# A change to a kernel

A Trainium2 kernel in Tile. Each change is traced through the code before it is run; then its result is given, and at the end why.

## The inputs

From the reference program:

~~~python
D_MODEL = 1024
BATCH = 1
SEQ = 1024
DEPTH = 1
GRID_W = 64
CTX_LEN = 256
HEAD_DIM = 64
A_HEADS = 4
A_KV_HEADS = 2
A_WIDTH = A_HEADS * HEAD_DIM
A_KV_WIDTH = A_KV_HEADS * HEAD_DIM
HY_WIDTH = 256
HY_ORDER = 2
HY_IN = (HY_ORDER + 1) * HY_WIDTH
HY_BANDS = 16
HY_EMB_DIM = 1 + 2 * HY_BANDS
HY_HIDDEN = 64
HY_FILTER_CH = 2 * HY_ORDER * HY_WIDTH
HY_FAST_DECAY = 0.3
HY_SLOW_DECAY = 1.5
HY_TARGET = 1e-2
D_HEADS = 4
D_VALUE_DIM = 2 * HEAD_DIM
D_WIDTH = D_HEADS * D_VALUE_DIM
D_QK_WIDTH = D_HEADS * 2 * HEAD_DIM
MIX_WIDTH = A_WIDTH + HY_WIDTH + D_WIDTH
IN_SPLITS = (A_WIDTH, A_WIDTH + A_KV_WIDTH, A_WIDTH + 2 * A_KV_WIDTH, A_WIDTH + 2 * A_KV_WIDTH + HY_IN, A_WIDTH + 2 * A_KV_WIDTH + HY_IN + D_QK_WIDTH, A_WIDTH + 2 * A_KV_WIDTH + HY_IN + 2 * D_QK_WIDTH)
IN_WIDTH = A_WIDTH + 2 * A_KV_WIDTH + HY_IN + 2 * D_QK_WIDTH + D_WIDTH
D_FF = 2816
ROPE_THETA = 10000.0
Q_BLOCK = 128
EPS = 1e-6
BLK = 128
NEG_INF = -1e30
SWA_WINDOW = 128
A_Q_HEADS = 4
def setup_inputs(seed=0):
    out = dict(first_inputs(seed))
    for name, value in second_inputs(seed + 1).items():
        if name != "x":
            out[name + "_2"] = value
    return out
def setup_inputs(seed=0):
    import zlib
    import numpy as np
    out = dict(_drawn_inputs(seed))
    spreads = {}
    factors = {'norm1_g': 7.293,
     'norm2_g': 5.349,
     'qn_a': 8.0,
     'kn_a': 8.0,
     'qn_d': 8.0,
     'kn_d': 8.0,
     'lam_q1': 8.0,
     'lam_k1': 8.0,
     'lam_q2': 8.0,
     'lam_k2': 8.0,
     'hy_conv_b': 3.788,
     'hy_fb3': 4.727,
     'hy_freq': 8.0,
     'g_out': 5.864,
     'ffn_conv_b': 8.0,
     'sinks_2': 64.0,
     'rel_bias_2': 7.745,
     'mla_q_norm_2': 8.0,
     'mla_kv_norm_2': 8.0,
     'b_route_group_2': 27.206,
     'b_route_expert_2': 21.636}
    for name, (base, spread) in spreads.items():
        noise = np.random.default_rng([zlib.crc32(name.encode()), seed]).standard_normal(out[name].shape)
        drawn = base * np.exp(spread * noise) if base else spread * noise
        out[name] = jnp.asarray(drawn.astype(out[name].dtype))
    for name, factor in factors.items():
        out[name] = (out[name] * factor).astype(out[name].dtype)
    return out
~~~

## The kernel

This version passes the check below. Parts that the changes do not touch are left out, as marked.

~~~python
import math
from contextlib import ExitStack
from functools import partial
import numpy as np
import concourse.bass as bass
import concourse.tile as tile
from concourse import mybir
from concourse._compat import with_exitstack
F32 = mybir.dt.float32
F32R = mybir.dt.float32r
I32 = mybir.dt.int32
AF = mybir.ActivationFunctionType
OP = mybir.AluOpType
AX = mybir.AxisListType
PSUM = bass.MemoryType.PSUM
DRAM = bass.MemoryType.DRAM
D = 1024
T = 1024
# ... lines 19 to 26 left out
class Kern:
    def __init__(self, ctx, tc, A):
# ... lines 29 to 31 left out
        self.dram = ctx.enter_context(tc.tile_pool(name="scr", bufs=1, space=DRAM))
# ... lines 33 to 60 left out
    def rows(self, p, first, last):
        o, (e, n) = ROWS[first][0], ROWS[last]
        rp = self.A["rowpack"]
        self.row = p.tile([128, e + n - o], F32, name="rows", bufs=1)
        self.nc.sync.dma_start(self.row, bass.AP(tensor=rp.tensor, offset=rp.offset + o, ap=[[0, 128], [1, e + n - o]]))
        self.row0 = o
# ... lines 67 to 74 left out
    def layer_norm(self, p, out, x, gb, parts=1, work=None, apply="svg"):
# ... lines 76 to 89 left out
        nc.scalar.activation(rs, mv[:, 1:2], AF.Sqrt, bias=self.bias(1e-5), scale=1.0 if work is None else 1.0 / D)
        nc.vector.reciprocal(rs, rs)
        if apply == "svg":
            nc.vector.tensor_scalar(nm, mv[:, 0:1], rs, -1.0, op0=OP.mult, op1=OP.mult)
            nc.scalar.activation(out, x, AF.Identity, bias=nm, scale=rs)
# ... lines 95 to 150 left out
class Rms:
# ... lines 152 to 165 left out
    def finish(self, width, eps=EPS):
# ... lines 167 to 169 left out
        k.nc.scalar.activation(r, self.ps[:, 0:self.n], AF.Sqrt, bias=k.bias(eps), scale=1.0 / width)
# ... lines 171 to 194 left out
def project_1(k):
# ... lines 196 to 202 left out
    with ExitStack() as es:
        hp = es.enter_context(tc.tile_pool(reuse_waits="tile", name="hT", bufs=1))
# ... lines 205 to 208 left out
        right = lambda e, name, bufs: e.enter_context(tc.tile_pool(reuse_waits="tile", name=name, bufs=bufs, side="right"))
        F = Filters(k, Fs)
        hyp, wp, mp = right(fs, "hyp1", 2), right(fs, "hyw", 2), right(fs, "fmat", 4)
        with tc.tile_pool(reuse_waits="tile", name="n1", bufs=1) as p, \
                tc.tile_pool(reuse_waits="tile", name="n1p", bufs=2, space=PSUM) as np_:
# ... lines 214 to 217 left out
            def moments(h):
                R.append(Rms(k, p, np_, 512, f"x{h}"))
                hs = slice(h * 512, (h + 1) * 512)
                acc = p.tile([128, 512], F32, name="xacc", bufs=1)
                for c in range(0, 8, 2):
                    xt = hp.tile([128, 2, 512], F32, name="hl", bufs=8)
                    x.tiles[h].append(xt)
                    nc.sync.dma_start(xt, A["xT"][c * 128:(c + 2) * 128, hs].rearrange("(c p) t -> p c t", p=128))
                    sq = p.tile([128, 2, 512], F32, name="xsq", bufs=2)
                    nc.scalar.activation(sq, xt, AF.Square)
# ... lines 228 to 237 left out
            for h in range(2):
                rs = R[h].spread(0, 4)
                hs = slice(h * 512, (h + 1) * 512)
                for c in range(8):
                    z = p.tile([128, 512], F32, name="xz", bufs=3)
                    if c % 2 == 0:
                        hl.tiles[h].append(hp.tile([128, 2, 512], F32R, name="hl", bufs=8))
                    modulate(k, x[:, c, hs], rs, k.a1[:, c, 0:1], k.sh1[:, c, 0:1], hh[:, c, hs], hl[:, c, hs], z,
                             "vg"[c % 2])
        def mixed(chs, g=None, ns=()):
            ns = list(ns)
            for ch in chs:
                for _ in project_hyena(k, ch, hh, hl, wp, hyp, pp):
                    for _ in range(ns.pop(0) if ns else 0):
# ... lines 252 to 278 left out
        vps = [es.enter_context(tc.tile_pool(reuse_waits="tile", name="vsp", bufs=2))]
# ... lines 280 to 282 left out
        mp = qs.enter_context(tc.tile_pool(reuse_waits="tile", name="p1m", bufs=1, space=PSUM, side="right"))
# ... lines 284 to 286 left out
        k.rows(tb, "qn_a", "kn_d")
# ... lines 288 to 298 left out
        def qk(ps, parts, t):
# ... lines 300 to 307 left out
            nc.vector.reduce_sum(st[:, :H], v3(sq), axis=AX.X)
            nc.scalar.activation(st[:, :H], st[:, :H], AF.Sqrt, bias=k.bias(EPS), scale=1.0 / 64)
# ... lines 310 to 357 left out
        def flush(lead):
            while len(waiting) > lead:
                waiting.pop(0)()
        def block(c0, n, tiles, fn, sub=lambda t: 0, w=None):
            wps.append(wps.pop(0))
            wh, wl = w or weights(wps[0], c0, n)
            for t in tiles:
# ... lines 365 to 370 left out
                if f:
                    waiting.append(f)
# ... lines 373 to 394 left out
        vps.append(es.enter_context(tc.tile_pool(reuse_waits="tile", name="vsq", bufs=4)))
# ... lines 396 to 420 left out
def project_hyena(k, ch, hh, hl, wp, p, pp):
    nc = k.nc
    wh = wp.tile([128, 8, 128], F32R, name="hywh")
    wl = wp.tile([128, 8, 128], F32R, name="hywl")
    raw = wp.tile([128, 8, 128], F32, name="hyraw", bufs=1)
# ... lines 426 to 441 left out
    nc.scalar.activation(o, u[:, 1:T + 1], AF.Identity, bias=k.cl("hy_conv_b", ch), scale=w(1))
# ... lines 443 to 458 left out
class Filters:
# ... lines 460 to 471 left out
    def network(self):
        k, p = self.k, self.p
        nc, A = k.nc, k.A
        with k.tc.tile_pool(reuse_waits="tile", name="fnet", bufs=2) as q:
# ... lines 476 to 487 left out
            for layer in range(2):
                for i in range(2):
                    x = q.tile([128, 512], F32, name="fx")
                    for e in range(2):
# ... lines 492 to 498 left out
                        nc.scalar.activation(x[es], ps[:64], AF.Identity, bias=hc[:64, layer:layer + 1],
                                             scale=hc[:64, 2:3])
# ... lines 501 to 510 left out
        nc.scalar.dma_start(self.dl, bass.AP(tensor=a.tensor, offset=a.offset, ap=[[0, 128], [1, 256]]))
    def taps(self, order):
# ... lines 513 to 518 left out
        if order == 0:
            self.ep = self.es.enter_context(k.tc.tile_pool(reuse_waits="tile", name="filE", bufs=1))
        self.E = [[self.ep.tile([128, 4, 2, 256], F32R, name=f"E{i}{x}", bufs=1) for x in "hl"] for i in range(2)]
        for n in range(4):
            sd = []
            for d in range(2):
                ps = pp.tile([128, 512], F32, name="fps")
                dc = p.tile([128, 2, 256], F32, name="dc")
                for e in range(2):
# ... lines 528 to 531 left out
                    nc.scalar.activation(dc[:, e], self.dl, AF.Exp,
                                         scale=self.tcol[:, kind * 4 + n:kind * 4 + n + 1])
# ... lines 534 to 544 left out
                sd.append(s)
            for (eh, el), op in zip(self.E, (OP.add, OP.subtract)):
# ... lines 547 to 561 left out
    def fetch(self, mps, n):
        for _ in range(n):
            kk = self.at % 8
            for i in range(2):
                m = mps[(2 * self.at + i) % len(mps)].tile([128, 2, 4, 128], F32R, name="fm")
                self.k.nc.gpsimd.dma_start(m, self.k.A["dfs"][kk, i].rearrange("p (s n c) -> p s n c", s=2, n=4))
                self.mats.append(m)
            self.at += 1
    def spectra(self, order, mps):
        k, p, pp = self.k, self.p, self.pp
        nc = k.nc
        (Ph, Pl), (Qh, Ql) = self.E
        for kk in range(8):
# ... lines 575 to 578 left out
            for i, (eh, el, e) in enumerate(((Ph, Pl, par), (Qh, Ql, 1 - par))):
                m = self.mats.pop(0)
# ... lines 581 to 585 left out
            for slot in range(3):
                t = p.tile([128, 2, 256], F32, name="dc")[:, 0]
                nc.scalar.activation(t, ps[:, 0:256], AF.Copy, scale=self.kc[:, kk, 2 * slot:2 * slot + 1])
# ... lines 589 to 605 left out
    def load(self, p, names, after=None):
# ... lines 607 to 617 left out
def _hyena(k, H, es):
# ... lines 619 to 621 left out
    mp = es.enter_context(tc.tile_pool(reuse_waits="tile", name="hdft2", bufs=1))
# ... lines 623 to 629 left out
    for order in range(2):
# ... lines 631 to 639 left out
        for c in range(2):
# ... lines 641 to 645 left out
            eo.append((te, to))
# ... lines 647 to 656 left out
        for kk in range(8):
# ... lines 658 to 678 left out
            Y.append((yh, yl))
# ... lines 680 to 682 left out
        for c in range(2):
            cs = slice(c * 128, (c + 1) * 128)
            sb = []
            for sym in range(2):
                ps = pp.tile([128, 512], F32, name="iv")
                ch = []
                for kk in range(8):
# ... lines 690 to 692 left out
                    ch.append((Y[kk][0][:, i, cs], Y[kk][1][:, i, cs], m[0][:, j], m[1][:, j]))
                k.mm3(ps, ch)
                t = p.tile([128, 512], F32, name="ivs")
                nc.scalar.activation(t, ps, AF.Copy, scale=k.rn[:, order * 2 + c:order * 2 + c + 1])
                sb.append(t)
# ... lines 698 to 703 left out
            nxt.append(o)
# ... lines 705 to 710 left out
def attention_1(k, later):
# ... lines 712 to 714 left out
    with ExitStack() as es:
# ... lines 716 to 723 left out
        k.rows(cp, "lam_q1", "lam_k2")
        def factor():
            lam = cp.tile([128, 2], F32, name="lam")
            lt = cp.tile([128, 64], F32, name="lt")
            for i in range(2):
                nc.vector.tensor_mul(lt, k.rw(f"lam_q{i + 1}"), k.rw(f"lam_k{i + 1}"))
                nc.vector.reduce_sum(lam[:, i:i + 1], lt, axis=AX.X)
# ... lines 731 to 735 left out
        def keys(i):
            kh = kp.tile([128, S_], F32R, name="kh")
            kl = kp.tile([128, S_], F32R, name="kl")
            for s, t in ((0, kh), (64, kl)):
                a = k.kT[i, s:s + 64]
                nc.gpsimd.dma_start(t, bass.AP(tensor=a.tensor, offset=a.offset, ap=[[0, 2], [S_, 64], [1, S_]]))
# ... lines 742 to 746 left out
        def soft(q, kh, kl, qb, name):
# ... lines 748 to 750 left out
            for i, (c0, n) in enumerate(((1024, 256), (0, 1024))):
# ... lines 752 to 756 left out
                nc.vector.reduce_max(m[:, i:i + 1], s, axis=AX.X, negate=True)
                S.append((c0, n, s))
# ... lines 759 to 774 left out
        def norm_row(ls, rows):
            ps = yp.tile([128, 512], F32, name="yps")
            for i, l in enumerate(ls):
                nc.vector.reciprocal(l, l)
                nc.tensor.matmul(ps[:rows, 256 + i * 128:256 + (i + 1) * 128], l.to_broadcast([128, rows]), k.ident,
                                 start=True, stop=True)
            r = p.tile([128, 256], F32, name="rl")
            nc.scalar.copy(r[:rows], ps[:rows, 256:512])
            return ps, r
        def pv_a(h, pair, v, PT, ls):
# ... lines 785 to 792 left out
            y = p.tile([128, 256], F32, name="yo")
            nc.vector.tensor_mul(y[:64], ps[:64, 256:512], r[:64])
            nc.sync.dma_start(k.yT[h * 64:(h + 1) * 64, pair * 256:(pair + 1) * 256], y[:64])
        def pv_d(h, pair, v, PT, ls):
# ... lines 797 to 803 left out
            y = p.tile([128, 256], F32, name="yo")
# ... lines 805 to 811 left out
        def score_d(qk, nlam, qb):
# ... lines 813 to 817 left out
            nc.scalar.activation(P1[:, 0:768], P1[:, 0:768], AF.Copy, scale=s)
# ... lines 819 to 821 left out
        def pairs():
            for g in range(2):
# ... lines 824 to 826 left out
                for h in (2 * g, 2 * g + 1):
                    q = queries(h)
                    for pair in range(4):
                        if h == 1 and pair == 0:
                            later(last[0])
                        yield partial(score_a, q, kh, kl), partial(pv_a, h, pair, v), pair
            nlam = factor()
            for h in range(4):
# ... lines 835 to 839 left out
                for pair in range(4):
                    yield partial(score_d, qk, nlam), partial(pv_d, h, pair, (vh, vl)), pair
        ahead(p, pairs(), turn, lambda pair: (NK, "a"), 2)
def modulation_2(k, p, pp, bank, b0, b1, load, queue):
# ... lines 844 to 856 left out
    for b in range(b0, b1):
        acc = p.tile([128, 256], F32, name="m2acc", bufs=2)
        for c in range(8):
# ... lines 860 to 870 left out
            if c == 5 and done:
                turn(*done.pop())
            if c % 2:
                yield
        done.append((b, acc))
    turn(*done.pop())
# ... lines 877 to 889 left out
def split(k, p, src, eng="g", wp=None, bufs=8):
    n = src.shape[1:]
    at = lambda t: t[:, 0:n[0]] if len(n) == 1 else t[:, 0:n[0] * n[1]].rearrange("p (c n) -> p c n", c=n[0])
    raw = at(raw_slot(p))
    wh, wl = (at((wp or p).tile([128, 1024], F32R, name="w", bufs=bufs)) for _ in range(2))
    k.nc.sync.dma_start(raw, src)
    k.hi(wh, raw)
    k.lo(wl, raw, wh, eng)
    return wh, wl
YB = 1
def merge_1(k, x1, act, ring, sp, q):
    nc, tc, A = k.nc, k.tc, k.A
    with ExitStack() as es:
# ... lines 903 to 907 left out
        W = {}
        def weights(cs, eng, wp=None):
            for c in cs:
                W[c] = split(k, ring, A["w_out"][c * 128:(c + 1) * 128], eng, wp)
# ... lines 912 to 939 left out
        for h in range(2):
# ... lines 941 to 945 left out
            for m in range(8):
# ... lines 947 to 950 left out
                k.mm3(ps, [(W[c][0][:, ms], W[c][1][:, ms], act[:, 0, c, hs], act[:, 1, c, hs]) for c in order])
# ... lines 952 to 974 left out
def ffn(k, x1, act, ring, pp):
    nc, tc, A = k.nc, k.tc, k.A
    with ExitStack() as es:
# ... lines 978 to 984 left out
        for g in range(NFF // 2):
            G, W = [], []
            for f in (2 * g, 2 * g + 1):
                wa = split(k, ring, A["w_up"][f])
# ... lines 989 to 995 left out
                nc.scalar.activation(t, a[:, 1:T + 1], AF.Identity, bias=k.cl("ffn_conv_b", f), scale=w(1))
# ... lines 997 to 999 left out
                wv = split(k, ring, A["w_up"][NFF + f])
# ... lines 1001 to 1007 left out
                G.append((gh, gl))
                W.append(split(k, ring, A["w_down"][f * 128:(f + 1) * 128], "g", p, 6))
            last = g == NFF // 2 - 1
            mh = [(m, h) for h in range(2) for m in range(8)] if last else [(m, h) for m in range(8) for h in range(2)]
            for m, h in mh:
                ms, hs = slice(m * 128, (m + 1) * 128), slice(h * 512, (h + 1) * 512)
                ps = pp.tile([128, 512], F32, name="fdn")
                k.mm3(ps, [(W[i][0][:, ms], W[i][1][:, ms], G[i][0][:, hs], G[i][1][:, hs]) for i in range(2)])
# ... lines 1016 to 1023 left out
def bias_rows(k, pp):
    nc, tc, A = k.nc, k.tc, k.A
    k.G = k.dram.tile([16, 384], F32, name="G")
    with tc.tile_pool(reuse_waits="tile", name="br", bufs=1) as p:
        rb = p.tile([32, 16], F32, name="rb")
        nc.sync.dma_start(rb, A["rel_bias"])
        for i, b in enumerate(BANDS):
# ... lines 1031 to 1034 left out
            nc.sync.dma_start(mk, bass.AP(tensor=a.tensor, offset=a.offset + i * 384, ap=[[0, 4], [1, 384]]))
# ... lines 1036 to 1042 left out
def columns(k, ring, c0, n):
    W = []
    m = 1024 // n if 1024 // n in (2, 4, 8) else 2
    for c in range(0, 8, m):
        h, l = split(k, ring, k.A["w_in_2"][c * 128:(c + m) * 128, c0:c0 + n].rearrange("(c p) n -> p c n", p=128))
        W += [(h[:, i], l[:, i]) for i in range(m)]
    return W
def band_values(k, gi, xh, xl, ring, p, pp, tp_):
# ... lines 1051 to 1054 left out
    W = columns(k, ring, vc, n)
    if n == 128:
        for h in range(2):
            ps = pp.tile([128, 512], F32, name="nps")
            hs = slice(h * 512, (h + 1) * 512)
            k.mm3(ps, [(*W[c], xh[:, c, hs], xl[:, c, hs]) for c in range(8)])
# ... lines 1061 to 1074 left out
    for b in range(8):
# ... lines 1076 to 1084 left out
        k.mm3(ps[:, :n], [(*st[c], *W[c]) for c in range(8)])
# ... lines 1086 to 1091 left out
def band_pair(k, gi, jk, xh, xl, ring, kp, pp):
# ... lines 1093 to 1095 left out
    for c0, n, dst in ((kc + jk * 128, 128, K), (qc + jk * 128 * rep, 128 * rep, Q)):
        W = columns(k, ring, c0, n)
        for j in range(n // 128):
# ... lines 1099 to 1104 left out
            for h in range(2):
# ... lines 1106 to 1113 left out
                k.mm3(o, [(W[c][0][:, js], W[c][1][:, js], *rh[c]) for c in range(8)])
# ... lines 1115 to 1127 left out
def band_units(k, gi, jk, QK, V, U, st, Y2, kp, p, sp, tp_, yp):
# ... lines 1129 to 1131 left out
    scale = 64 ** -0.5
    W = 128 if dil == 8 else 256
    c0 = 256 - W
    first = lambda b: b == 0 if dil == 1 else (b % 2 == 0 if dil == 4 else True)
    def scores(h, u, q, kh, kl, B):
# ... lines 1137 to 1140 left out
        n = 512 // W
        for i0 in range(0, 4, n):
            S = sp.tile([128, n, W], F32, name="bS")
            for i in range(i0, i0 + n):
# ... lines 1145 to 1147 left out
                if first(b):
                    o, ks = S[:, i - i0, W - 128:W], slice(b * 128, b * 128 + 128)
                nc.tensor.matmul(o, qs, kh[:, ks], start=True, stop=False)
                nc.tensor.matmul(o, qs, kl[:, ks], start=False, stop=True)
            if W == 256 and first(4 * u + i0):
                parts = ((0, 128), (1, 0))
                for i, w0 in parts:
                    nc.vector.scalar_tensor_tensor(P[:, i0 + i, w0:], S[:, i, w0:], scale, B[:, 255 - w0::-1],
                                                   op0=OP.mult, op1=OP.add)
            else:
                nc.vector.scalar_tensor_tensor(P[:, i0:i0 + n, c0:], S, scale, Br(c0, n), op0=OP.mult, op1=OP.add)
        us = slice(4 * u, 4 * u + 4)
        m, l = st[:, 0, h, us], st[:, 1, h, us]
        nc.vector.reduce_max(m, P[:, :, c0:], axis=AX.X)
# ... lines 1162 to 1172 left out
    def product(h, u, v, P):
# ... lines 1174 to 1176 left out
        if W == 128:
# ... lines 1178 to 1198 left out
        if W == 128:
            todo = [(4 * u + i, 2 * i + 1, 1, i) for i in range(4)]
        else:
            todo = []
            for i in range(-1, 4):
# ... lines 1204 to 1206 left out
                if own and nxt:
                    todo.append((b, 2 * i + 1, 2, i))
                elif own:
                    todo.append((b, 2 * i + 1, 1, i))
                elif nxt:
                    todo.append((b, 0, 1, 0))
# ... lines 1213 to 1226 left out
    for e in range(2):
# ... lines 1228 to 1231 left out
        for r in range(rep):
# ... lines 1233 to 1235 left out
            nc.sync.dma_start(B, bass.AP(tensor=g.tensor, offset=g.offset, ap=[[1, 128], [1, 256]]))
            for u in range(2):
                yield partial(scores, h, u, Q[e * rep + r], kh, kl, B), partial(product, h, u, v)
# ... lines 1239 to 1280 left out
def band_mix(k, U, F, p):
    nc = k.nc
    def rows(g, j, hs):
        f = p.tile([128, 512], F32, name="bmf")
        for e in range(2):
            a = F[g, 2 * j + e, hs]
            nc.sync.dma_start(f[64 * e:64 * e + 64], bass.AP(tensor=a.tensor, offset=a.offset, ap=[[0, 64], [1, 512]]))
        u = p.tile([128, 512], F32, name="bmu")
        nc.sync.dma_start(u, U[g][2 * j:2 * j + 2, :, hs].rearrange("h d t -> (h d) t"))
        nc.vector.tensor_mul(u, u, f)
        return u
    for h in range(2):
        hs = slice(h * 512, (h + 1) * 512)
        for j in range(2):
            nc.sync.dma_start(k.mixT[j * 128:(j + 1) * 128, hs], rows(0, j, hs))
        for j in range(2):
            acc = p.tile([128, 512], F32, name="bma")
            nc.gpsimd.tensor_add(acc, rows(1, j, hs), rows(2, j, hs))
            nc.gpsimd.tensor_add(acc, acc, rows(3, j, hs))
            nc.sync.dma_start(k.mixT[256 + j * 128:256 + (j + 1) * 128, hs], acc)
def bands(k, act, ring, ap, np_, kp, p, ps_, then):
    nc = k.nc
    xh, xl = act[:, 0], act[:, 1]
    U, ST = [], []
    sp, tp_, yp = ps_
    pp = np_[1]
    k.rows(p, "sinks_2", "sinks_2")
# ... lines 1308 to 1312 left out
    for n, (gi, jk) in enumerate(todo):
        if jk == 0:
            U.append(k.dram.tile([4, 64, T], F32, name=f"bU{gi}"))
            st = p.tile([128, 2, 4, 8], F32, name="bst")
        for scores, product in band_units(k, gi, jk, QK.pop((gi, jk)), V[gi], U[gi], st, Y2, kp, p, sp, tp_, yp):
            waiting.append((product, scores()))
# ... lines 1319 to 1321 left out
            if len(waiting) > 1:
                f, P = waiting.pop(0)
                f(P)
        if jk == BANDS[gi][3] // 2 - 1:
            ST.append(band_stats(k, gi, st))
# ... lines 1327 to 1337 left out
def mla_project(k, act, ct, kr, ring, pp):
    nc, tc, A = k.nc, k.tc, k.A
    with tc.tile_pool(reuse_waits="tile", name="mp", bufs=2) as p:
        tab = p.tile([128, 8, 2, 32], F32, name="mtab", bufs=1)
        nc.sync.dma_start(tab, A["rope2"].rearrange("(t p) (s d) -> p t s d", p=128, s=2))
        W = columns(k, ring, 2816, 416)
        for t in range(8):
            sl = slice(t * 128, (t + 1) * 128)
            ps = pp.tile([128, 512], F32, name="fup")[:, 0:416]
            k.mm3(ps, [(act[:, 0, c, sl], act[:, 1, c, sl], *W[c]) for c in range(8)])
# ... lines 1348 to 1350 left out
            for i, (a, b) in enumerate(((0, 256), (256, 384))):
                nc.scalar.activation(sq[:, :b - a], ps[:, a:b], AF.Square, accum_out=st[:, i:i + 1])
                nc.scalar.activation(st[:, i:i + 1], st[:, i:i + 1], AF.Sqrt, bias=k.bias(EPS), scale=1.0 / (b - a))
            nc.vector.reciprocal(st, st)
            for i, (a, b) in enumerate(((0, 256), (256, 384))):
                nc.scalar.activation(n[:, a:b], ps[:, a:b], AF.Copy, scale=st[:, i:i + 1])
# ... lines 1357 to 1366 left out
            for i in range(3):
# ... lines 1368 to 1370 left out
                else:
                    nc.scalar.activation(ct[:, i, sl], tp[:, i], AF.Copy, scale=g)
# ... lines 1373 to 1381 left out
class Latent:
# ... lines 1383 to 1467 left out
    def run(self, es, mix, after):
        k = self.k
        nc, tc = k.nc, k.tc
        scale = 96 ** -0.5
        pool = lambda name, bufs, **kw: es.enter_context(
            tc.tile_pool(reuse_waits="tile", name=name, bufs=bufs, side="right", **kw))
        self.sets.append(pool("ak1", 1))
        p = self.ring = pool("ma", 2)
        sp, yp = pool("mS", 2, space=PSUM), pool("mY", 1, space=PSUM)
        self.tp.append(pool("mT", 1, space=PSUM))
# ... lines 1478 to 1484 left out
        def soft(tiles, h, b):
# ... lines 1486 to 1499 left out
            nc.vector.reduce_max(m, S[:, :n], axis=AX.X)
            nc.vector.tensor_scalar(m, m, -scale, None, op0=OP.mult)
            P = p.tile([128, T], F32, name="mP", bufs=4)
            l = p.tile([128, 1], F32, name="ml", bufs=8)
            nc.scalar.activation(P[:, :n], S[:, :n], AF.Exp, bias=m, scale=scale, accum_out=l)
# ... lines 1505 to 1539 left out
        def pairs():
            nxt = self.first
            for hg in range(8 // HG):
                tiles = nxt
                more = self.heads(hg + 1) if hg + 1 < 8 // HG else None
                for h in range(HG):
                    for pair in range(3, -1, -1):
# ... lines 1547 to 1550 left out
                        if (hg, h, pair) == (8 // HG - 1, 0, 0):
                            self.tp.pop(0)
                            self.left.close()
                            after()
                        yield partial(soft, tiles, h), partial(pv, tiles, hg, h, pair), pair
        ahead(p, pairs(), turn, lambda pair: (8, "m"), 2)
def ahead(p, pairs, turn, chunks, lead):
    waiting, done = [], []
    def step():
        P, l, b, ctx, i = waiting.pop(0)
# ... lines 1561 to 1566 left out
        ctx["ls"].append(l)
        if i == 1:
            done.append(ctx)
    for score, pv, pair in pairs:
        ctx = {"ls": [], "pv": pv}
        for i in range(2):
            b = 2 * pair + i
            P, l = score(b)
            waiting.append((P, l, b, ctx, i))
            if i == 1 and done:
                d = done.pop(0)
# ... lines 1578 to 1584 left out
ALPHA = 2.0 ** 0.25
NX = 15
# ... lines 1587 to 1589 left out
class Merge2:
    def __init__(self, k, es):
        nc, A = k.nc, k.A
        self.k = k
        k.x3r = k.dram.tile([T, D], F32, name="x3r")
        pool = lambda name, **kw: es.enter_context(k.tc.tile_pool(name=name, bufs=1, reuse_waits="tile", **kw))
        wp = pool("w2")
        self.p, self.pp = pool("m2in"), pool("m2p", space=PSUM)
        self.W = []
        for c in range(8):
            raw = self.raw()
            nc.sync.dma_start(raw, A["w_out_2"][c * 128:(c + 1) * 128])
            h, l = (wp.tile([128, D], F32R, name=f"w2{x}{c}") for x in "hl")
            k.hi(h, raw)
            k.lo(l, raw, h)
            self.W.append((h, l))
    def raw(self):
        return self.p.tile([128, D], F32, name="m2raw", bufs=3)
    def run(self, rp, moe):
# ... lines 1609 to 1611 left out
        with ExitStack() as es:
            pool = lambda name, bufs, **kw: es.enter_context(
                tc.tile_pool(name=name, bufs=bufs, reuse_waits="tile", side="right", **kw))
# ... lines 1615 to 1618 left out
            nc.vector.tensor_scalar(aI, k.ident, ALPHA, None, op0=OP.mult)
            gb = p.tile([128, 2, D], F32, name="ln1b", bufs=1)
            r = A["ln1_rows"]
            nc.sync.dma_start(gb, bass.AP(tensor=r.tensor, offset=r.offset, ap=[[0, 128], [D, 2], [1, D]]))
# ... lines 1623 to 1626 left out
            nc.sync.dma_start(br, bass.AP(tensor=r.tensor, offset=r.offset, ap=[[0, 128], [1, 36]]))
            rt = Route(k, rp)
            ends = {3: 4, 6: 3, 7: 1}
            for t in range(8):
# ... lines 1631 to 1643 left out
                ch = [[(mh[:, c], ml[:, c], self.W[c][0][:, hs], self.W[c][1][:, hs]) for c in range(8)] for hs in halves]
# ... lines 1645 to 1652 left out
                nc.sync.dma_start(k.x3r[ts], z)
# ... lines 1654 to 1669 left out
class Route:
    def __init__(self, k, p):
# ... lines 1672 to 1675 left out
        k.iy, k.ix = (c.tile([128, 32 + NX], I32, name=n) for n in ("iy", "ix"))
        k.xe = c.tile([1, 16], I32, name="xe")
        k.nx = c.tile([1, 1], I32, name="nxi")
# ... lines 1679 to 1686 left out
        self.E = self.new(128, 2, 8, 4, 8)
        low = self.E[:, 0, 0:4].rearrange("p t g e -> p (t g e)")
# ... lines 1689 to 1693 left out
        self.before = f32(self.low)[0:32, 0:33]
# ... lines 1695 to 1702 left out
    def first_max(self, x, m, n):
        V = self.k.nc.vector
        mx = self.new(128, m)
        V.reduce_max(mx, x, axis=AX.X)
# ... lines 1707 to 1710 left out
        ix = self.new(128, m)
        V.tensor_reduce(ix, eq, axis=AX.X, op=OP.min)
        V.tensor_scalar(ix, ix, 100.0, None, op0=OP.add)
        V.tensor_tensor(eq, it, ix[:, :, None].to_broadcast([128, m, n]), op=OP.is_equal)
        return mx, ix, eq
    def tokens(self, t0, m):
# ... lines 1717 to 1727 left out
        V.reduce_sum(el, sel.rearrange("p t g e -> p t e g"), axis=AX.X)
# ... lines 1729 to 1732 left out
        for j, o in enumerate((o1, o2)):
            V.tensor_tensor(self.E[:, j, hs], o[:, :, None].to_broadcast([128, m, 4, 8]), ob, op=OP.mult)
        self.later = partial(self.gates, hs, m, g, gm, m1, m2)
        if t0 + m < 8:
            self.later()
    def gates(self, hs, m, g, gm, m1, m2):
# ... lines 1739 to 1744 left out
        V.reduce_sum(pg, ex, axis=AX.X)
# ... lines 1746 to 1759 left out
    def slots(self, t0, m, pp):
# ... lines 1761 to 1763 left out
        E = self.E.rearrange("p j t g e -> p j t (g e)")
        ts = slice(t0, t0 + m)
        OH = self.OH
        V.tensor_add(OH[:, ts], E[:, 0, ts], E[:, 1, ts])
# ... lines 1768 to 1779 left out
        V.tensor_tensor(tmp, E[:, :, ts], pos[:, None].to_broadcast([128, 2, m, 32]), op=OP.mult)
# ... lines 1781 to 1784 left out
        V.reduce_sum(pj, tmp, axis=AX.X)
        self.tiles(tj, pj, 0.0)
        V.scalar_tensor_tensor(pj, tj, -128.0, pj, op0=OP.mult, op1=OP.add)
        for j in range(2):
            V.scalar_tensor_tensor(self.Eo[:, j, ts], tj[:, j, :, None].to_broadcast([128, m, 32]), 0.5, E[:, j, ts],
                                   op0=OP.is_lt, op1=OP.mult)
        for t in range(t0, t0 + m):
            for j in range(2):
# ... lines 1793 to 1795 left out
                self.oh.append(oh)
# ... lines 1797 to 1799 left out
    def indices(self, at, rows):
        k, V = self.k, self.k.nc.vector
        no = self.new(128, at.stop - at.start)
        V.tensor_scalar(no, rows, 0.0, 4096.0, op0=OP.is_equal, op1=OP.mult)
        V.scalar_tensor_tensor(k.iy[:, at], no, -1.0, rows, op0=OP.add, op1=OP.add)
        V.tensor_single_scalar(k.ix[:, at], k.iy[:, at], 1, op=OP.arith_shift_right)
    def extra(self, pp):
# ... lines 1807 to 1809 left out
        E = self.E.rearrange("p j t g e -> p (j t) (g e)")
# ... lines 1811 to 1813 left out
            mm(cn[0:32, 0:1], f32(self.OH)[:, t], k.ones[:, 0:1], start=t == 0, stop=t == 7)
        nx = new(32, 1)
        self.tiles(nx, cn[0:32, 0:1], -1.0)
        xb = pp.tile([128, 64], F32, name="xb")[:, 0:33]
        mm(xb, nx.to_broadcast([32, 128]), self.before, start=True, stop=True)
        xs = new(128, 33)
        V.tensor_copy(xs, xb)
        xj = new(128, 2, 8)
        t16 = tmp.rearrange("p j t e -> p (j t) e")
        V.tensor_tensor(t16, E, xs[:, None, 0:32].to_broadcast([128, 16, 32]), op=OP.mult)
        V.reduce_sum(xj.rearrange("p j t -> p (j t)"), t16, axis=AX.X)
        V.tensor_add(xj, xj, tj)
        V.tensor_scalar(tj, tj, 0.5, 0.0, op0=OP.is_gt, op1=OP.add)
        V.tensor_mul(xj, xj, tj)
        n = NX + NX % 2
        ips = pp.tile([128, 64], F32, name="rps")[:, 0:n]
        ot = self.Eo[:, :, :, 0:n]
        V.tensor_tensor(ot.rearrange("p j t n -> p (j t) n"), iota[:, None, 1:1 + n].to_broadcast([128, 16, n]),
                        xj.rearrange("p j t -> p (j t)")[:, :, None].to_broadcast([128, 16, n]), op=OP.is_equal)
        for t in range(8):
            for j in range(2):
                mm(ips, self.oh[2 * t + j], ot[:, j, t], start=t + j == 0, stop=t + j == 8)
        self.indices(slice(32, 32 + NX), ips[:, 0:NX])
        for tab, i in zip(k.tab, (k.iy, k.ix)):
            nc.sync.dma_start(tab.rearrange("(e p) o -> p (e o)", p=128), i[:, 32:])
        self.later()
        V.tensor_copy(k.nx, xs[0:1, 32:33])
        a = t16[0:1]
        V.tensor_tensor(a, iota[0:1, 0:16, None].to_broadcast([1, 16, 32]),
                        xs[0:1, None, 1:33].to_broadcast([1, 16, 32]), op=OP.is_ge)
        xf = new(1, 16)
        V.reduce_sum(xf, a, axis=AX.X)
        V.tensor_copy(k.xe, xf)
class Weights:
    def __init__(self, k, raw, n):
        self.k, self.slots, self.i, self.q, self.first = k, [raw] * n, 0, [], True
        A = k.A
        self.src = (src for e in range(32) for src in self.chunks(A["w_gu"][e], A["w_dn"][e]))
    @staticmethod
    def chunks(gu, dn):
        return [gu[c * 128:(c + 2) * 128].rearrange("(c p) n -> p c n", p=128) for c in range(0, 8, 2)] + [
            dn[c * 128:(c + 1) * 128] for c in range(2)]
    def load(self, n, after=None):
        for _ in range(n):
            if len(self.q) == len(self.slots):
                return
            src = next(self.src, None)
            if src is None:
                return
            p = self.slots[self.i % len(self.slots)]
            self.i += 1
            self.q.append(self.fetch(p, src, self.slots.count(p), after=after))
    def fetch(self, p, src, bufs, name="eraw", after=None):
        raw = p.tile([128, 1024], F32, name=name, bufs=bufs)
        if after is not None:
            self.k.nc.gpsimd.tensor_copy(raw[:, 0:1], after)
        self.k.nc.sync.dma_start(raw if len(src.shape) == 2 else raw.rearrange("p (c n) -> p c n", c=2), src)
        return raw
    def split(self, p, other=None):
        k, W = self.k, []
        for i in range(6):
            raw = self.fetch(*other[i], 2, "eyo") if other else self.q.pop(0)
            h, l = (p.tile([128, 1024], F32R, name="ew", bufs=16) for _ in range(2))
            k.hi(h, raw)
            k.lo(l, raw, h, "g" if i in (2, 5) or self.first else "v")
            W.append((h, l))
            if not other:
                self.load(1)
        self.first = False
        return W
class Experts:
    def __init__(self, k, p, es):
        self.k, self.p = k, p
        pool = lambda name, bufs: es.enter_context(k.tc.tile_pool(reuse_waits="tile", name=name, bufs=bufs, space=PSUM))
        self.xg = [p.tile([128, D], F32, name=f"xg{i}", bufs=1) for i in range(2)]
        for x in self.xg:
            k.nc.gpsimd.memset(x, 0.0)
        self.tp, self.gp, self.hp, self.yp = pool("eT", 2), pool("eG", 2), pool("eH", 1), pool("eY", 1)
    def rows(self, ix):
# ... lines 1893 to 1900 stand in the diff
        for g in range(2):
            ps = self.tp.tile([128, 4, 128], F32, name="etp")
            for c in range(4):
                o = (4 * g + c) * 128
                k.nc.tensor.transpose(ps[:, c], x[:, o:o + 128], k.ident)
            gs = slice(4 * g, 4 * g + 4)
            k.hi(xh[:, gs], ps)
            k.lo(xl[:, gs], ps, xh[:, gs])
        return xh, xl
    def ffn(self, xt, W, iy):
        k, p = self.k, self.p
        nc = k.nc
        ps = self.gp.tile([128, 512], F32, name="egu")
        at = lambda w, c: w[:, c % 2 * 512:c % 2 * 512 + 512]
        k.mm3(ps, [(xt[0][:, c], xt[1][:, c], *(at(w, c) for w in W[c // 2])) for c in range(8)])
        a = p.tile([128, 256], F32, name="ea")
        nc.scalar.activation(a, ps[:, 0:256], AF.Silu)
        nc.vector.tensor_mul(a, a, ps[:, 256:512])
        tp = self.hp.tile([128, 2, 128], F32, name="ehp")
        for i in range(2):
            nc.tensor.transpose(tp[:, i], a[:, i * 128:(i + 1) * 128], k.ident)
        ht = p.tile([128, 2, 2, 128], F32R, name="eht")
        k.hi(ht[:, 0], tp)
        k.lo(ht[:, 1], tp, ht[:, 0])
        yps = self.yp.tile([128, D], F32, name="eyp")
        for h in range(2):
            hs = slice(h * 512, (h + 1) * 512)
            k.mm3(yps[:, hs], [(ht[:, 0, c], ht[:, 1, c], *(w[:, hs] for w in W[4 + c])) for c in range(2)])
# ... lines 1929 to 1935 stand in the diff
    n = nc.values_load(k.nx[0:1, 0:1], min_val=0, max_val=NX,
                       skip_runtime_bounds_check_because="2048 rows over 32 experts of 128 leave at most 15 tiles")
    with tc.For_i(0, n, 1) as i:
        e = nc.values_load(k.xe[0:1, bass.ds(i, 1)], engines=[SP], min_val=0, max_val=31,
                           skip_runtime_bounds_check_because="a sum of at most one expert's number")
        of = lambda a: A[a][bass.ds(e, 1)].rearrange("e d n -> (e d) n")
        w = W.split(wp, [(E.p, src) for src in W.chunks(of("w_gu"), of("w_dn"))])
        iy, ix = (E.p.tile([128, 1], I32, name=n) for n in ("eiy", "eix"))
        for at, tab in zip((iy, ix), k.tab):
            nc.sync.dma_start(at, tab[bass.ds(i * 128, 128)])
        E.ffn(E.rows(ix), w, iy)
class Finish:
    def __init__(self, k, p):
        nc, A = k.nc, k.A
        self.k, self.p = k, p
        self.gb = p.tile([128, 2, D], F32, name="lngb", bufs=1)
        a = A["ln2_rows"]
        nc.sync.dma_start(self.gb, bass.AP(tensor=a.tensor, offset=a.offset, ap=[[0, 128], [D, 2], [1, D]]))
        self.z = [p.tile([128, D], F32, name="fz", bufs=8) for t in range(8)]
        for t, z in enumerate(self.z):
            nc.sync.dma_start(z, k.x3r[tokens(t)])
            nc.scalar.activation(z, z, AF.Copy, scale=ALPHA)
    def run(self, q, out):
        k, p = self.k, self.p
        nc = k.nc
        y = k.y.rearrange("(t j) d -> t j d", j=2)
        rows = []
        for t in range(8):
            rows.append(q.tile([128, 2, D], F32, name="fy", bufs=8))
            nc.sync.dma_start(rows[t], y[tokens(t)])
        for t, z in enumerate(self.z):
            for j in range(2):
                nc.vector.scalar_tensor_tensor(z, rows[t][:, j], k.gate[:, t, j:j + 1], z, op0=OP.mult, op1=OP.add)
            k.layer_norm(p, z, z, self.gb, 1, rows[t][:, 0] if t < 7 else None, "svg" if t < 5 else "v")
            nc.sync.dma_start(out[tokens(t)], z)
def _vec(a, n):
    return np.ascontiguousarray(a).reshape(n, 128).T
def layout(inp):
    g = {n: np.asarray(a) for n, a in inp.items()}
    o = {}
    o["xT"] = np.ascontiguousarray(g["x"][0].T)
    o["ctxT"] = np.ascontiguousarray(g["ctx"][0].T)
    cp = np.zeros((128, sum(n for _, n in COLS.values())), np.float32)
    for name, (off, n) in COLS.items():
        a = g[name].reshape(-1)
        cp[:, off:off + n] = _vec(a, n)
    o["colpack"] = cp
    rows = []
    for name in ROWS:
        rows.append(g[name].reshape(-1))
    o["rowpack"] = np.concatenate(rows)[None]
    for name in ("w_mod", "w_in", "hy_fw1", "hy_fw2"):
        o[name] = g[name][0]
    o["w_out"] = g["w_out"][0]
    o["w_up"] = np.ascontiguousarray(g["w_up"][0].reshape(8, 128, 2 * NFF, 128).transpose(2, 1, 0, 3)).reshape(
        2 * NFF, 128, 1024)
    o["w_down"] = g["w_down"][0]
    o["w_in_2"] = g["w_in_2"][0]
    o["rel_bias"] = g["rel_bias_2"]
    uq = g["w_uq_2"][0].reshape(256, 4, 2, 96)
    r = uq[..., 64:]
    rs = np.concatenate([r[..., 16:], r[..., :16]], -1)
    o["w_uq"] = np.concatenate([a.reshape(256, 4, -1) for a in (uq[..., :64], r, rs)], 2).reshape(256, 1024)
    o["w_ukv"] = np.ascontiguousarray(g["w_ukv_2"][0].reshape(128, 4, 2, 2, 64).transpose(0, 1, 3, 2, 4)).reshape(
        128, 1024)
    o["w_out_2"] = g["w_out_2"][0]
    o["w_route"] = np.concatenate(
        [g["w_route_group_2"][0], g["w_route_expert_2"][0].transpose(1, 0, 2).reshape(D, 32)], 1)
    o["b_route"] = np.concatenate([g["b_route_group_2"].reshape(-1), g["b_route_expert_2"].reshape(-1)])[None]
    o["w_gu"] = np.concatenate([g["w_expert_gate_2"][0], g["w_expert_up_2"][0]], 2)
    o["w_dn"] = g["w_expert_down_2"][0]
    o["ln1_rows"] = np.concatenate([g["ln1_g_2"], g["ln1_b_2"]], 0)
    o["ln2_rows"] = np.concatenate([g["ln2_g_2"], g["ln2_b_2"]], 0)
    o["hy_fw3b"] = np.concatenate([g["hy_fw3"][0], g["hy_fb3"]], 0)
    o["hy_cols"] = np.stack([g["hy_fb1"][0], g["hy_fb2"][0], g["hy_freq"][0]], 1)
    o.update(tables())
    return o
def _parts(a):
    def cut(x):
        m, e = np.frexp(x)
        return np.ldexp(np.rint(m * 4096.0), e - 12)
    h = cut(a)
    return h.astype(np.float32), cut(a - h).astype(np.float32)
def _bucket(dist):
    if dist < 16:
        return dist
    a = np.log(np.float32(dist) / np.float32(16)) / np.float32(math.log(2048 / 16)) * np.float32(16)
    return min(16 + int(a), 31)
def tables():
    o = {}
    inv = np.float32(10000.0) ** (-np.arange(16, dtype=np.float32) / np.float32(16))
    tok = np.arange(T)
    rows, cols = (tok // 64).astype(np.float32), (tok % 64).astype(np.float32)
    ang = np.concatenate([rows[:, None] * inv, cols[:, None] * inv], 1).astype(np.float32)
    cos, sin = np.cos(ang), np.sin(ang)
    r = np.zeros((T, 2, 64), np.float32)
    r[:, 0, 0::2], r[:, 0, 1::2] = cos, cos
    r[:, 1, 0::2], r[:, 1, 1::2] = -sin, sin
    o["rope"] = r.reshape(T, 128)
    n = np.arange(512)
    pos = np.stack([n, 1023 - n, n + 1, 1024 - n])
# ... lines 2037 to 2048 left out
    Ce, Se = np.cos(2 * th * m * nn), np.sin(2 * th * m * nn)
    Se[:, 0] = 1.0 - 2.0 * (np.arange(512) % 2)
    Co, So = np.cos(th * (2 * m + 1) * nn), np.sin(th * (2 * m + 1) * nn)
    o["dft"] = np.stack([np.stack(_parts(a)) for a in (Ce, Se, Co, So, Ce.T, Se.T)])
    o["dfs"] = np.ascontiguousarray(o["dft"][:4].reshape(2, 2, 2, 4, 128, 4, 128).transpose(0, 5, 1, 4, 2, 3, 6)).reshape(
        8, 2, 128, 1024)
    kcol = np.zeros((8, 128, 6))
    for kk in range(8):
        f = 2 * (np.arange(128) + (kk % 4) * 128) + kk // 4
        c, s = np.cos(th * f / 2) / 1024, np.sin(th * f / 2) / 1024
        kcol[kk] = np.stack([c, s, s, -c, c, s], 1)
    kcol[0, 0] = np.array([1, 0, 0, 0, 0, 1]) / 2048
    inv2 = np.float32(10000.0) ** (-np.arange(0, 32, 2, dtype=np.float32) / np.float32(32))
    ang = (tok.astype(np.float32)[:, None] * inv2[None]).astype(np.float32)
    cos, sin = np.cos(ang), np.sin(ang)
    o["rope2"] = np.concatenate([cos, cos, -sin, sin], 1)
    o["rope2T"] = np.concatenate([np.tile(np.concatenate([c, d], 1).T, (2, 1)) for c, d in ((cos, cos), (-sin, sin))])
    o["bucket"] = np.zeros((4, 32, 384), np.float32)
    o["bandmask"] = np.full((4, 384), -1e30, np.float32)
    for i, b in enumerate(BANDS):
        for x in range(383):
            dist = x - 127
            if 0 <= dist <= b[6] and (b[5] < 8 or dist % 2 == 0):
                o["bandmask"][i, x] = 0.0
                o["bucket"][i, _bucket(dist * b[5]), x] = 1.0
    o["hy_kcol"] = np.ascontiguousarray(kcol.transpose(1, 0, 2)).astype(np.float32)
    return o
def network(k, out):
    nc, tc = k.nc, k.tc
    k.yT = k.dram.tile([D, T], F32, name="yT")
    k.mixT = k.dram.tile([D, T], F32, name="mixT")
    k.x2T = k.dram.tile([D, T], F32, name="x2T")
    project_1(k)
    with ExitStack() as hs:
        H = Hyena(k, hs)
        attention_1(k, H.prefetch)
        H.run()
    with ExitStack() as right, ExitStack() as left, ExitStack() as banks:
        pool = lambda es, name, bufs=1, **kw: es.enter_context(
            tc.tile_pool(reuse_waits="tile", name=name, bufs=bufs, **kw))
        act = pool(left, "act").tile([128, 2, 8, T], F32R, name="act")
        kr = pool(right, "krp", side="right").tile([128, T], F32R, name="krope")
        r2 = right.enter_context(ExitStack())
        ring = [(pool(r2, "ring", side="right"), 6)]
        q = pool(r2, "sq", 3, side="right")
        ring = Ring(*ring, (pool(r2, "ring2", side="right"), 2))
        sp = pool(banks, "nps", 2, space=PSUM)
        with ExitStack() as fs:
            with ExitStack() as xs:
                x1 = pool(xs, "x1p").tile([128, 8, T], F32, name="x1")
                merge_1(k, x1, act, ring, sp, q)
                pp = pool(fs, "ffp", 3, space=PSUM)
                ffn(k, x1, act, ring, pp)
            bias_rows(k, pp)
            ct = pool(r2, "cTp", side="right").tile([128, 3, T], F32, name="cT")
            mla_project(k, act, ct, kr, ring, pp)
        with ExitStack() as bs:
            kp, p = pool(bs, "bkv", 2, side="right"), pool(bs, "bn", 2, side="right")
            ps = [pool(bs, n, b, side="right", space=PSUM) for n, b in (("bS", 3), ("bT", 2), ("bY", 1))]
            mla = []
            def then():
                mla.append(Latent(k, ct, kr, ring))
                return mla[0].start()
            U, ST = bands(k, act, ring, left, (banks, sp), kp, p, ps, then)
        r2.close()
        def mix(p):
            band_mix(k, U, band_weights(k, ST, p), p)
        with ExitStack() as ms:
            later = []
            mla[0].run(r2, mix, lambda: later.append(Merge2(k, ms)))
            right.close()
            w = Weights(k, pool(right, "eraw", side="right"), 16)
            with ExitStack() as rs:
                later[0].run(pool(rs, "rt"), w)
                w.slots += [pool(right, "eraw2", side="right")] * 8
                w.load(8)
        with ExitStack() as es:
            wp, p = pool(es, "ew"), pool(es, "ex", 2)
            E = Experts(k, p, es)
            rows = lambda e: E.rows(k.ix[:, e:e + 1])
            x = rows(0)
            w.load(8, k.ix[:, 0:1])
            for e in range(32):
                if e == 12:
                    extra_tiles(k, E, w, wp)
                    x = rows(e)
                nx = rows(e + 1) if e + 1 not in (12, 32) else None
                E.ffn(x, w.split(wp), k.iy[:, e:e + 1])
                x = nx
        right.close()
        F = Finish(k, pool(right, "fin", 2, side="right"))
        F.run(pool(right, "fin2", side="left"), out)
def kernel(**inputs):
    import concourse.bacc as bacc
    from concourse.bass_utils import run_bass_kernel_spmd
    nc = bacc.Bacc("TRN2", target_bir_lowering=False, num_devices=1)
    arrays, A = {}, {}
    for name, a in layout(inputs).items():
        a = np.ascontiguousarray(a)
        arrays[f"in_{name}_dram"] = a
        A[name] = nc.dram_tensor(f"in_{name}_dram", a.shape, mybir.dt.from_np(a.dtype), kind="ExternalInput").ap()
    out = nc.dram_tensor("out_0_dram", (T, D), F32, kind="ExternalOutput").ap()
    with tile.TileContext(nc) as tc, ExitStack() as es:
        network(Kern(es, tc, A), out)
    r = run_bass_kernel_spmd(nc, [arrays], core_ids=[0])
    return np.asarray(r.results[0]["out_0_dram"]).reshape(1, T, D)
~~~

## The check

Each version is built for the chip and then run in the instruction-level simulator with its race detector on. The run must end, and the outputs must be finite and agree with the reference within bounds. A version can fail by a data race, a semaphore race, a deadlock, NaN or inf, wrong values, a read of memory that it has not written, or a refusal by the build. The simulator fills memory that was never written with NaN and refuses most reads of bytes that still belong to an earlier tile. Tile gives a tile its slot at its first write; tiles of one tag take their slots in the order in which the code first writes them, while other ready work may be reordered; a deadlock over slots is found when the kernel is built. The race detector takes semaphore waits and drains, with what follows from them, as order. Queue order serves between TensorE's matmuls and transposes, except in the row-tile case below; on another engine it does not order a compute instruction's write after an earlier compute instruction's read, whatever the distance. It also counts as data races, when nothing orders them, two engines on one PSUM bank and 32-partition quadrant, reads included; two matmuls from different row tiles of one tiling mode into one bank and quadrant; and two Pool instructions in which different Q7 cores both read or both write the same 16 partitions, the cores being counted from each operand's start partition. A wait on an engine's compute instruction covers its earlier compute instructions. Most reads of SBUF or PSUM bytes last written under another tensor's name are refused, padding included.

## Change 1, to the kernel above

~~~diff
--- before.py
+++ after.py
@@ -1893,8 +1893,8 @@
         k, p = self.k, self.p
         x = self.xg.pop(0)
         self.xg.append(x)
-        k.nc.gpsimd.indirect_dma_start(out=x, out_offset=None, in_=k.x3r,
-                                       in_offset=bass.IndirectOffsetOnAxis(ap=ix, axis=0), bounds_check=T - 1,
+        k.nc.gpsimd.indirect_dma_start(out=x[0:64], out_offset=None, in_=k.x3r,
+                                       in_offset=bass.IndirectOffsetOnAxis(ap=ix[0:64], axis=0), bounds_check=T - 1,
                                        oob_is_err=False)
         xh = p.tile([128, 8, 128], F32R, name="xth", bufs=2)
         xl = p.tile([128, 8, 128], F32R, name="xtl", bufs=2)
@@ -1929,7 +1929,7 @@
         yo = p.tile([128, D], F32, name="eyo", bufs=2)
         nc.scalar.copy(yo[:, 0:512], yps[:, 0:512])
         nc.vector.tensor_copy(yo[:, 512:1024], yps[:, 512:1024])
-        nc.gpsimd.indirect_dma_start(out=k.y, out_offset=bass.IndirectOffsetOnAxis(ap=iy, axis=0), in_=yo,
+        nc.gpsimd.indirect_dma_start(out=k.y, out_offset=bass.IndirectOffsetOnAxis(ap=iy[0:64], axis=0), in_=yo[0:64],
                                      in_offset=None, bounds_check=2 * T - 1, oob_is_err=False)
 def extra_tiles(k, E, W, wp):
     nc, tc, A = k.nc, k.tc, k.A
~~~

### Trace

1. Hunk by hunk.
 - `Experts.rows`: the gather's destination shrinks from `x` (128 x 1024 fp32 of `xg0`/`xg1`) to `x[0:64]`, and its index column from `ix` to `ix[0:64]`. Source `k.x3r` and `bounds_check=T - 1` stay.
 - `Experts.ffn`: the scatter to `k.y` takes `iy[0:64]` and `yo[0:64]` instead of all 128 partitions. `bounds_check=2 * T - 1` stays.
 - Pool tags, PSUM banks and tile sizes are unchanged.

2. Are the new operands legal? `ix` is `k.ix[:, e:e + 1]`, or the tile `eix` of [128, 1] I32, so `ix[0:64]` is [64, 1] starting at partition 0. `x[0:64]` is [64, 1024], and the counts agree, one index per row. On the scatter `iy[0:64]` and `yo[0:64]` are also 64 and 64. Both DMAs are indirect and issued from Pool, which is where the Trainium skill's DMA page places indirect DMAs. Nothing here is refused.

3. Do partitions 64 to 127 of `x` become an unwritten read? `k.nc.tensor.transpose(ps[:, c], x[:, o:o + 128], k.ident)` still reads all 128 partitions. `Experts.__init__` runs `k.nc.gpsimd.memset(x, 0.0)` on both `xg` tiles over the full shape, under the same names. Rows 64 to 127 are therefore zeros for every expert. A zero row gives Silu(0) * 0 = 0, and `yo[64:128]` is finite. The memset closes this.

4. Does the shorter access lose an ordering? The gather still writes `x` and the transposes still read it, so the dependencies remain on the same tile. As traced, each call of `rows` takes the other `xg` tile than the call before it, and the call after next overwrites the first 64 rows read by this call's transposes, a tracked overlap. `yo` is written whole by ScalarE and VectorE, each 512 columns, and the scatter reads columns from both. Narrowing partitions leaves both overlaps in place, so no unordered pair appears.

5. Which slots does each expert use? In `slots`, `pj` is reduced with a position per expert, `tj` is a tile number, and `scalar_tensor_tensor(pj, tj, -128.0, pj, ...)` brings the position into a tile of 128. `self.Eo` keeps tile 0 by `op0=OP.is_lt` against 0.5. The values text in `extra_tiles` states "2048 rows over 32 experts of 128". So slots 0 to 127 of the first tile are all in use before an extra tile begins. The lines forming `pos` and `oh` are left out, but the tile width of 128 is on the page.

6. How many assignments per expert? T = 1024 tokens with two choices each is 2048 over 32 experts, a mean of exactly 64. Unless every expert has exactly 64, at least one exceeds it. The route biases are scaled by 27.206 and 21.636, which makes an exact balance implausible. First trip, e = 0: with, for instance, 90 rows, slots 64 to 89 hold valid `iy`, yet the scatter sends only 0 to 63. Middle and last experts behave likewise, and a full expert loses 64 rows. In the extra loop, tab rows 64 to 127 are loaded into `eiy`/`eix` and likewise dropped.

7. Could the dropped rows be handled by another scatter? An extra tile starts at position 128, by the -128 step of `pj`. Positions 64 to 127 belong to tile 0 alone, so no other call carries them.

8. What does `Finish.run` read? `y = k.y.rearrange("(t j) d -> t j d", j=2)` and `nc.sync.dma_start(rows[t], y[tokens(t)])` for t = 0 to 7 read all 2048 rows. In the printed code the only writer of `k.y` is the scatter. Its allocation is left out, so no initial fill can be seen. Every missing row therefore keeps the simulator's NaN fill.

9. Does the NaN reach the output? `scalar_tensor_tensor(z, rows[t][:, j], k.gate[:, t, j:j + 1], z, op0=OP.mult, op1=OP.add)` multiplies NaN by the gate and adds it into `z`; the layer norm then spoils that token's row, stored by `dma_start(out[tokens(t)], z)`. A zero gate would not help either.

10. Weighing. Legality, ordering and the zeroed half of `xg` all close. The loss of slots 64 to 127 holds on every schedule. It should first show as NaN from never-written rows of `k.y`; classing it as an unwritten read is the near alternative, and finite wrong values would require an unseen clearing of `k.y`. The forecast is failure by NaN.

Verdict before the run: it produces NaN or inf (chance of passing: 3 in 100).

### Result

The version produced NaN or inf.

~~~text
NonfiniteError: ymoe_22481 has 16384 nan elements, 6.25%
~~~

## Trying a fix

Step 8 found this fault. `ymoe` likely names `k.y`: 16384 NaN elements are 16 rows of 1024, and 6.25% makes 262144, one `fy` tile of [128, 2, 1024]. Both DMAs need a companion for partitions 64 to 127; mending the scatter alone would store zero rows.

~~~diff
--- before.py
+++ after.py
@@ -1894,7 +1894,8 @@
         x = self.xg.pop(0)
         self.xg.append(x)
-        k.nc.gpsimd.indirect_dma_start(out=x[0:64], out_offset=None, in_=k.x3r,
-                                       in_offset=bass.IndirectOffsetOnAxis(ap=ix[0:64], axis=0), bounds_check=T - 1,
-                                       oob_is_err=False)
+        for s in (slice(0, 64), slice(64, 128)):
+            k.nc.gpsimd.indirect_dma_start(out=x[s], out_offset=None, in_=k.x3r,
+                                           in_offset=bass.IndirectOffsetOnAxis(ap=ix[s], axis=0), bounds_check=T - 1,
+                                           oob_is_err=False)
         xh = p.tile([128, 8, 128], F32R, name="xth", bufs=2)
         xl = p.tile([128, 8, 128], F32R, name="xtl", bufs=2)
@@ -1930,6 +1931,7 @@
         nc.scalar.copy(yo[:, 0:512], yps[:, 0:512])
         nc.vector.tensor_copy(yo[:, 512:1024], yps[:, 512:1024])
-        nc.gpsimd.indirect_dma_start(out=k.y, out_offset=bass.IndirectOffsetOnAxis(ap=iy[0:64], axis=0), in_=yo[0:64],
-                                     in_offset=None, bounds_check=2 * T - 1, oob_is_err=False)
+        for s in (slice(0, 64), slice(64, 128)):
+            nc.gpsimd.indirect_dma_start(out=k.y, out_offset=bass.IndirectOffsetOnAxis(ap=iy[s], axis=0), in_=yo[s],
+                                         in_offset=None, bounds_check=2 * T - 1, oob_is_err=False)
 def extra_tiles(k, E, W, wp):
     nc, tc, A = k.nc, k.tc, k.A
~~~

Each DMA still carries 64 rows, and the two halves together cover every slot, so every row of `k.y` is written from its gathered token. No tile or bank is added. The new risks are index columns and data that start at partition 64, and twice as many indirect DMAs, whose overlaps on `x`, `yo` and `k.y` Tile has to order. Ordinary tile dependencies cover these, so a pass is expected. Chance of passing: 90 in 100.

The patched version was refused by the build.

~~~text
AssertionError: indirect_dma_start: the index AP on ix_22476 can start at SBUF partition 64, but it must start at partition 0. The chip reads the indices correctly only from there. Put the indices in a tile or slice that starts at partition 0, such as idx[:n]. This check applies only to the index AP.
  line 2154, in kernel: network(Kern(es, tc, A), out)
  line 2131, in network: x = rows(0)
  line 2130, in <lambda>: rows = lambda e: E.rows(k.ix[:, e:e + 1])
  line 1897, in rows: k.nc.gpsimd.indirect_dma_start(out=x[s], out_offset=None, in_=k.x3r,
~~~

### A second try, on top of the first

The first try named the right fault, but its patch fell short: the build refused its form, so whether the lost rows were cured was not tested. In the message, 2154, 2131, 2130 and 1897 are line numbers, and partition 64 is where `ix[s]` starts when `s` is `slice(64, 128)`. Under `x = rows(0)`, `ix` is `k.ix[:, 0:1]`, so its upper half starts at partition 64. An index AP must start at partition 0. `iy[s]` in `Experts.ffn` has the same slip, which the build had not reached. If the calls of 64 rows are kept, the repair must bring the upper indices down to partitions 0 to 63 while data stays at 64 to 127. An engine keeps its lanes, so a DMA moves them. Taking the targets from the tags `eix` and `eiy`, which `extra_tiles` already uses, should add no SBUF.

~~~diff
--- before.py
+++ after.py
@@ -1894,8 +1894,10 @@
         x = self.xg.pop(0)
         self.xg.append(x)
-        for s in (slice(0, 64), slice(64, 128)):
+        up = p.tile([128, 1], I32, name="eix")
+        k.nc.sync.dma_start(up[0:64], ix[64:128])
+        for s, at in ((slice(0, 64), ix), (slice(64, 128), up)):
             k.nc.gpsimd.indirect_dma_start(out=x[s], out_offset=None, in_=k.x3r,
-                                           in_offset=bass.IndirectOffsetOnAxis(ap=ix[s], axis=0), bounds_check=T - 1,
-                                           oob_is_err=False)
+                                           in_offset=bass.IndirectOffsetOnAxis(ap=at[0:64], axis=0),
+                                           bounds_check=T - 1, oob_is_err=False)
         xh = p.tile([128, 8, 128], F32R, name="xth", bufs=2)
         xl = p.tile([128, 8, 128], F32R, name="xtl", bufs=2)
@@ -1931,7 +1933,9 @@
         nc.scalar.copy(yo[:, 0:512], yps[:, 0:512])
         nc.vector.tensor_copy(yo[:, 512:1024], yps[:, 512:1024])
-        for s in (slice(0, 64), slice(64, 128)):
-            nc.gpsimd.indirect_dma_start(out=k.y, out_offset=bass.IndirectOffsetOnAxis(ap=iy[s], axis=0), in_=yo[s],
-                                         in_offset=None, bounds_check=2 * T - 1, oob_is_err=False)
+        up = p.tile([128, 1], I32, name="eiy")
+        nc.sync.dma_start(up[0:64], iy[64:128])
+        for s, ia in ((slice(0, 64), iy), (slice(64, 128), up)):
+            nc.gpsimd.indirect_dma_start(out=k.y, out_offset=bass.IndirectOffsetOnAxis(ap=ia[0:64], axis=0),
+                                         in_=yo[s], in_offset=None, bounds_check=2 * T - 1, oob_is_err=False)
 def extra_tiles(k, E, W, wp):
     nc, tc, A = k.nc, k.tc, k.A
~~~

All four index operands now start at partition 0, and each pair of DMAs covers 128 slots. Tags `eix` and `eiy` have two slots each: in an extra trip one holds the loaded column and one its lowered half, so no slot wait closes a cycle. The remaining risk is the small SBUF copy and the added indirect DMAs, all with tracked dependencies. Only the index side was refused, so data at partition 64 should stand. Chance of passing: 87 in 100.

The patched version passed the check.

The pass confirms that nothing is lost once the upper 64 slots are gathered and scattered too, and that index columns lowered to partition 0 are accepted; the patched version was not run on a chip. The patch cures the fault. It keeps 64 rows per indirect DMA but gives up the single call on each side, adding an index copy and a second call. No run tested either hunk alone. Reading `ymoe` as `k.y` rests on a left-out allocation. The second try's "An engine keeps its lanes" is too broad: TensorE's transposes in this kernel move data across partitions. A DMA is one way to lower the indices, not the only one.

## Why change 1 failed

The rule that decides the case is a matter of coverage: each slot that the code packs must be both gathered and scattered, since every row of `k.y` is read at the end. It comes from the code's tile width of 128 and the final read; the checker's NaN fill only makes a missing row show. Before the change both indirect DMAs spanned all 128 partitions.

The refusal shows a second rule, stated by the build: the index AP of an indirect DMA must start at partition 0, because the chip reads the indices correctly only from there; the data operand is not bound by that check.

A chip would be harmed by the change too, by the code itself: the missing rows would hold whatever HBM held before and be added into the output.

The trace in hindsight. The forecast was right. Steps 6 to 8 decided it: a mean of 2048 / 32 = 64, slots 64 to 127 dropped, no other scatter, and a final read of every row.

Step 6's "90 rows" was an illustration, and its claim of imbalance was a guess from the bias factors; the result confirms it. Steps 5 and 8 rested partly on left-out lines (`pos`, `oh`, the allocation of `k.y`). The NaN settles that no hidden fill clears the missing rows, closing the doubt in step 10 about finite wrong values, and the pass of the patched version fits steps 5 and 7. The path through the gated add in step 9 was likely not reached, since the count fits the load itself.

Step 2 was right for `ix[0:64]` and `iy[0:64]`, but it did not name the start partition as a condition on an index operand. The first try ran into that.

To carry over. When a change narrows a gather or scatter over packed slots, compare the kept width with the width at which the slot code packs, then check whether a later read covers the rows that no longer get written. When such a DMA is cut into parts, check that each index operand still starts at partition 0.
